# A change to a kernel

A Trainium2 kernel in Tile. Each change is traced through the code before it is run; then its result is given, and at the end why.

## The inputs

From the reference program:

~~~python
D_MODEL = 1024
BATCH = 1
SEQ = 512
DEPTH = 1
CHUNK = 64
EPS = 1e-6
A_HEADS = 8
A_DK = 128
A_DV = 128
A_QK = A_HEADS * A_DK
A_V = A_HEADS * A_DV
CONV_W = 4
CONV_CH = 2 * A_QK + A_V
B_HEADS = 8
B_DK = 128
B_DV = 128
B_K = B_HEADS * B_DK
B_V = B_HEADS * B_DV
IN_SPLITS = (A_QK, A_QK, A_V, A_HEADS, A_HEADS, A_V, B_K, B_V, B_K, B_V, D_MODEL, D_MODEL)
IN_WIDTH = 3 * A_QK + 2 * A_V + 2 * A_HEADS + 2 * B_K + 2 * B_V + 2 * D_MODEL
N_KEYS = 128
N_EXPERTS = N_KEYS * N_KEYS
P_HEADS = 8
P_DKEY = 256
P_DHALF = P_DKEY // 2
P_TOPK = 16
P_TOKEN_BLOCK = 128
kernel_name = 'hybrid_gdn_hgrn2_peer_block'
_drawn_inputs = setup_inputs
def setup_inputs(seed: int = 0) -> dict:
    key = jax.random.key(seed)
    ks = jax.random.split(key, 20)
    def nrm(k, shape, scale):
        return jax.random.normal(k, shape, jnp.float32) * scale
    x = nrm(ks[0], (BATCH, SEQ, D_MODEL), 1.0)
    norm1 = 1.0 + nrm(ks[1], (DEPTH, D_MODEL), 0.02)
    w_in = nrm(ks[2], (DEPTH, D_MODEL, IN_WIDTH), D_MODEL ** -0.5)
    conv_a = nrm(ks[3], (DEPTH, CONV_W, CONV_CH), CONV_W ** -0.5)
    a_log = jnp.log(jax.random.uniform(ks[4], (DEPTH, A_HEADS), jnp.float32, 1.0, 16.0))
    dt = jnp.exp(jax.random.uniform(ks[5], (DEPTH, A_HEADS), jnp.float32, math.log(1e-3), math.log(1e-1)))
    dt_bias = dt + jnp.log(-jnp.expm1(-dt))
    a_onorm = 1.0 + nrm(ks[6], (DEPTH, A_DV), 0.02)
    b_lower_bound = 1.0 + nrm(ks[7], (DEPTH + 1, B_K), 0.1)
    b_onorm = 1.0 + nrm(ks[8], (DEPTH, B_DV), 0.02)
    w_branch_a = nrm(ks[9], (DEPTH, A_V, D_MODEL), A_V ** -0.5)
    w_branch_b = nrm(ks[10], (DEPTH, B_V, D_MODEL), B_V ** -0.5)
    w_out = nrm(ks[11], (DEPTH, D_MODEL, D_MODEL), D_MODEL ** -0.5)
    norm2 = 1.0 + nrm(ks[12], (DEPTH, D_MODEL), 0.02)
    w_pq = nrm(ks[13], (DEPTH, D_MODEL, P_HEADS * P_DKEY), D_MODEL ** -0.5)
    sub_keys = nrm(ks[14], (DEPTH, 2, P_HEADS, N_KEYS, P_DHALF), P_DHALF ** -0.5)
    expert_u = nrm(ks[15], (DEPTH, N_EXPERTS, D_MODEL), D_MODEL ** -0.5)
    expert_v = nrm(ks[16], (DEPTH, N_EXPERTS, D_MODEL), P_HEADS ** -0.5)
    final_norm = 1.0 + nrm(ks[17], (D_MODEL,), 0.02)
    return {'x': x, 'norm1': norm1, 'w_in': w_in, 'conv_a': conv_a, 'a_log': a_log,
            'dt_bias': dt_bias, 'a_onorm': a_onorm, 'b_lower_bound': b_lower_bound,
            'b_onorm': b_onorm, 'w_branch_a': w_branch_a, 'w_branch_b': w_branch_b,
            'w_out': w_out, 'norm2': norm2, 'w_pq': w_pq, 'sub_keys': sub_keys,
            'expert_u': expert_u, 'expert_v': expert_v, 'final_norm': final_norm}
def setup_inputs(seed=0):
    import zlib
    import numpy as np
    out = dict(_drawn_inputs(seed))
    spreads = {}
    factors = {'a_onorm': 40.328,
     'b_lower_bound': 5.023,
     'b_onorm': 42.051,
     'final_norm': 23.588,
     'norm2': 14.812}
    for name, (base, spread) in spreads.items():
        noise = np.random.default_rng([zlib.crc32(name.encode()), seed]).standard_normal(out[name].shape)
        drawn = base * np.exp(spread * noise) if base else spread * noise
        out[name] = jnp.asarray(drawn.astype(out[name].dtype))
    for name, factor in factors.items():
        out[name] = (out[name] * factor).astype(out[name].dtype)
    return out
~~~

## The kernel

This version passes the check below. Parts that the changes do not touch are left out, as marked.

~~~python
import math
import numpy as np
from contextlib import ExitStack
import concourse.bass as bass
import concourse.tile as tile
from concourse import mybir
from concourse._compat import with_exitstack
F32 = mybir.dt.float32
F32R = mybir.dt.float32r
I32 = mybir.dt.int32
U32 = mybir.dt.uint32
U8 = mybir.dt.uint8
BF16 = mybir.dt.bfloat16
F16 = mybir.dt.float16
AF = mybir.ActivationFunctionType
OP = mybir.AluOpType
AX = mybir.AxisListType
PSUM = bass.MemoryType.PSUM
P = 128
T = 512
D = 1024
DC = D // P
H = 8
NC_ = T // P
NL = 7
EPS = 1e-6
NEG = -1e30
OFF = dict(a_q=0, a_k=1024, a_v=2048, a_beta=3072, a_alpha=3080, a_gate=3088, b_f=4112, b_i=5136,
           b_q=6160, b_gate=7184, g_a=8208, g_b=9232)
UW = 128
HEAD = ("a_k", "a_q", "b_q", "a_v", "b_f", "b_i", "b_gate", "a_gate")
ND = 384
NT = ND // P
NX = 16
NM = ND - NX
KP = 16
TB = 8
TS = 32
NPRE = 30
GSCALE = 32768.0
ABUF = 3
SUBN = 5
RB = dict(a_k=2, a_q=2, a_v=2, a_gate=2, b_f=2, b_q=2, b_i=2, b_gate=2)
WB = 3
PLB = 2
MMB = 2
G_UNITS = [(k, j) for k in ("g_a", "g_b") for j in range(8)]
GSPREAD = (4, 0, 1, 1, 0, 1, 0, 0)
NPROJ = 64 + 14
CT = 64
TAIL = 2
EARLY = 2
GPOS = 2
BIAS = (-600, -100, -50, 0, 0)
C4 = 4
NTWO = 4
SC1 = 9
W1 = 7
LB = 8
SC2 = 12
ACCV = (1, 2, 3, 4, 5, 6, 7)
HC = 8
HLIST = 17
DECODE = {1: (0, 1), 3: (2, 3), 5: (4, 5), 6: (6,)}
HEND = 3
HSTEP = 4
NDMA = 4
LISTS = (10, 26)
HSTART = 18
GPS = 4
ROWB = 5
LEAD = 3
LAG = 2
GB = 4
R1 = 2.66
R2 = 1.05
NCAND = 50
START = (16, 24, 29, 33, 36, 38, 40)
def unit_list():
    us = [(k, h) for h in range(8) for k in HEAD]
    us += [(k, j) for k in ("g_a", "g_b", "w_a", "w_b") for j in range(8)]
    us += [("w_out", j) for j in range(8)]
    us += [("w_pq", j) for j in range(16)]
    return us
UNITS = {u: i for i, u in enumerate(unit_list())}
def cmaj(v):
    return np.ascontiguousarray(v.reshape(-1, P).T)
def layout(inp):
    mats = {k: (inp["w_in"][0], o) for k, o in OFF.items()}
    mats["w_a"] = (inp["w_branch_a"][0], 0)
    mats["w_b"] = (inp["w_branch_b"][0], 0)
    mats["w_out"] = (inp["w_out"][0], 0)
    mats["w_pq"] = (inp["w_pq"][0], 0)
    wu = np.empty((len(UNITS), P, DC, UW), np.float32)
    for (k, j), i in UNITS.items():
        m, o = mats[k]
        wu[i] = m[:, o + j * UW:o + (j + 1) * UW].reshape(DC, P, UW).transpose(1, 0, 2)
    a = {}
    a["xT"] = np.ascontiguousarray(inp["x"][0].T.reshape(DC, P, T).transpose(1, 0, 2))
    a["wu"] = wu
    wab = inp["w_in"][0][:, OFF["a_beta"]:OFF["a_gate"]]
    a["wab"] = np.ascontiguousarray(wab.reshape(DC, P, 16).transpose(1, 0, 2))
    a["convw"] = np.ascontiguousarray(inp["conv_a"][0].reshape(4, 24, P).transpose(2, 1, 0))
    a["vecs"] = np.ascontiguousarray(np.concatenate(
        [cmaj(inp["norm1"][0]), cmaj(inp["norm2"][0]), cmaj(inp["final_norm"]),
         cmaj(inp["b_lower_bound"][0]), cmaj(inp["b_lower_bound"][1]),
         cmaj(inp["a_onorm"][0]), cmaj(inp["b_onorm"][0])], axis=1))
    a["subk"] = np.ascontiguousarray(inp["sub_keys"][0].transpose(3, 1, 0, 2).reshape(P, 16, P))
    a["norm2"] = np.ascontiguousarray(inp["norm2"][0])
    a["fnorm"] = np.ascontiguousarray(inp["final_norm"])
    u = inp["expert_u"][0]
    for k in ("u", "v"):
        e = inp["expert_" + k][0].reshape(P, P, D)
        a["e" + k] = np.ascontiguousarray(e.transpose(1, 0, 2)).reshape(P * P, D)
    a["eut"] = np.ascontiguousarray(u.reshape(P, P, DC, P).transpose(1, 3, 2, 0))
    a["rows"] = np.ascontiguousarray(np.concatenate([inp["a_log"], inp["dt_bias"]], axis=0))
    return a
class Flow:
    def __init__(self, nc):
        self.nc, self.pos = nc, 0
        self.eng, self.ready, self.used, self.slots, self.last = {}, {}, {}, {}, {}
        self.dma, self.ln = 0.0, False
        self.rounded, self.held = False, []
    def keys(self, ap):
        if hasattr(ap, "bass_ap"):
            ap = ap.bass_ap
        elif not hasattr(ap, "tensor"):
            return []
        if ap.tensor.space != bass.MemoryType.SB or not hasattr(ap.tensor, "tag"):
            return [(ap.tensor.name, 0)]
        dims = [list(d) for d in ap.ap]
        lo = ap.offset % dims[0][0] if dims[0][0] else ap.offset
        hi = lo + sum(max(d[0], 0) * (d[1] - 1) for d in dims[1:])
        return [(ap.tensor.name, q) for q in range(lo // 128, hi // 128 + 1)]
# ... lines 135 to 226 left out
    def wait(self, src, dst):
        if src == dst:
            return {"DVE": 127, "Pool": 96}.get(src, 0)
        return 900 if src == "dma" else 270 if dst == "PE" else 70 if src == "Pool" else 140 if src == "Activation" else 197
    def when(self, tiles):
        at = 0.0
# ... lines 233 to 244 left out
    def pe(self):
        return self.eng.get("PE", 0.0)
@with_exitstack
def build(ctx, tc, I, O):
    nc = tc.nc
    cst = ctx.enter_context(tc.tile_pool(name="cst", bufs=1))
    def mm(o, l, r, start=True, stop=True):
        nc.tensor.matmul(o, l, r, start=start, stop=stop)
    def act(o, i, f, **kw):
        nc.scalar.activation(o, i, f, **kw)
    vec, gps, pe = nc.vector, nc.gpsimd, nc.tensor
    def in_order(start):
        last = {}
        for ins in nc.cur_bb.bb.instructions[start:]:
            prev = last.get(ins.engine)
            if prev is not None:
                tc.add_manual_dep(ins, prev.name, mybir.DependencyInfo(
                    mybir.DependencyClass.NoSync, mybir.DependencyReason.DATA), reason="order")
            last[ins.engine] = ins
    mark = len(nc.cur_bb.bb.instructions)
    nc.scalar.preload_act_table_set("exp_and_others")
    vecs = cst.tile([P, 42], F32, name="vecs")
    nc.scalar.dma_start(vecs, I["vecs"])
    n1, n2, nf = vecs[:, 0:8], vecs[:, 8:16], vecs[:, 16:24]
    bl0, bl1 = vecs[:, 24:32], vecs[:, 32:40]
    aon, bon = vecs[:, 40:41], vecs[:, 41:42]
    convw = cst.tile([P, 24, 4], F32, name="convw")
    nc.scalar.dma_start(convw, I["convw"])
    rows = cst.tile([P, 2, 8], F32, name="rows")
    nc.scalar.dma_start(rows, I["rows"].partition_broadcast(P))
    ident = cst.tile([P, P], F32, name="ident")
    identb = cst.tile([P, P], BF16, name="identb")
    ut = cst.tile([P, P], F32, name="ut")
    neg = cst.tile([P, P], BF16, name="neg")
    ones2 = cst.tile([P, 2], F32, name="ones2")
    vec.memset(ones2, 1.0)
    onesm = cst.tile([P, P], F32, name="onesm")
    vec.memset(onesm, 1.0)
    mhalf = cst.tile([P, 32], F32, name="mhalf")
    vec.memset(mhalf, -0.5)
    sel32 = cst.tile([P, 32], BF16, name="sel32")
    sel4 = cst.tile([P, 4], BF16, name="sel4")
    id16 = cst.tile([32, 16, 16], F32, name="id16")
    minv = cst.tile([P, 16], F32, name="minv")
    idl = cst.tile([P, 32], F32, name="idl")
    mh = cst.tile([P, 5, NC_ * 16], U8, name="mh")
    lb2 = cst.tile([P, 8], F32, name="lb2")
    oml2 = cst.tile([P, 8], F32, name="oml2")
    noml2 = cst.tile([P, 8], F32, name="noml2")
    ci = cst.tile([P, P], I32, name="ci")
    ri = cst.tile([P, P], I32, name="ri")
    si = cst.tile([P, 32], I32, name="si")
    gps.iota(ci, pattern=[[1, P]], base=0, channel_multiplier=0)
    gps.iota(ri, pattern=[[0, P]], base=0, channel_multiplier=1)
# ... lines 299 to 306 left out
    i16 = cst.tile([32, 16, 16], F32, name="i16")
    gps.iota(i16, pattern=[[1, 16], [-1, 16]], base=0, channel_multiplier=0, allow_small_or_imprecise_dtypes=True)
    vec.tensor_scalar(id16, i16, 0.0, None, OP.is_equal)
    def late_constants(ini):
        mx = ini.tile([P, 8], F32, name="mx")
        e0 = ini.tile([P, 8], F32, name="e0")
        e1 = ini.tile([P, 8], F32, name="e1")
        vec.tensor_tensor(mx, bl0, bl1, OP.max)
        vec.tensor_tensor(e0, bl0, mx, OP.subtract)
        vec.tensor_tensor(e1, bl1, mx, OP.subtract)
        yield
        act(e0, e0, AF.Exp)
# ... lines 319 to 334 left out
        vec.tensor_scalar(rl, ri[:, 0:32], 31, None, OP.bitwise_and)
        vec.tensor_tensor(ge, rl, ci[:, 0:32], OP.is_gt)
        vec.tensor_tensor(le, rl, ci[:, 0:32], OP.is_lt)
        vec.tensor_tensor(idl, rl, ci[:, 0:32], OP.is_equal)
        vec.tensor_tensor(xi, rl, ci[:, 0:32], OP.bitwise_xor)
        for l in range(5):
            vec.tensor_scalar(sh, xi, l, None, OP.logical_shift_right)
            vec.tensor_scalar(lv, sh, 1, None, OP.is_equal)
            s = 1 << l
            if l == 4:
                vec.scalar_tensor_tensor(hv, lv, -1.0, ge, OP.mult, OP.mult)
                vec.tensor_copy(minv, hv[:, 0:16])
            vec.tensor_tensor(lv, lv, le, OP.mult)
            half = lv.rearrange("p (n u s) -> p n u s", u=2, s=s)[:, :, 1, :]
            for c in range(NC_):
                vec.tensor_copy(mh[:, l, c * 16:(c + 1) * 16].rearrange("p (n s) -> p n s", s=s), half)
    def rsq(out, ss, scale):
        n = out.shape[1]
        gps.tensor_scalar(out, ss, scale, EPS, OP.mult, OP.add)
        gps.tensor_tensor(out, out, mhalf[:, 0:n], OP.pow)
    def parts3(dst, src, scr):
        vec.tensor_copy(dst[:, 0, :], src)
        vec.tensor_tensor(scr, src, dst[:, 0, :], OP.subtract)
        vec.tensor_copy(dst[:, 1, :], scr)
        vec.tensor_tensor(dst[:, 2, :], scr, dst[:, 1, :], OP.subtract)
    dram = ctx.enter_context(tc.tile_pool(name="dram", bufs=1, space=bass.MemoryType.DRAM))
    x2D = dram.tile([T // P, P, D], F32, name="x2D")
    sgD = dram.tile([2, DC, P, T], F32, name="sgD")
    obD = dram.tile([H, P, T], F32, name="obD")
    gD = dram.tile([T // TS, P, P, TS], F32, name="gD")
    hxD = dram.tile([NX, D], F32, name="hxD")
    st1 = ctx.enter_context(ExitStack())
    x2pool = st1.enter_context(tc.tile_pool(name="x2pool", bufs=1))
    ogA = x2pool.tile([P, H, T], F32, name="ogA")
    x2T = ogA
    acc = x2pool.tile([P, T], F32, name="acc")
    wpool = st1.enter_context(tc.tile_pool(name="wpool", bufs=3))
    hpool = st1.enter_context(tc.tile_pool(name="hpool", bufs=1))
    hhi = hpool.tile([P, DC, T], F32R, name="hhi")
    hlo = hpool.tile([P, DC, T], F32R, name="hlo")
    st2 = st1.enter_context(ExitStack())
    def unscaled(src, g, c):
        act(hhi[:, c, :], src[:, c, :], AF.Copy, scale=g[:, c:c + 1])
        vec.scalar_tensor_tensor(hlo[:, c, :], src[:, c, :], g[:, c:c + 1], hhi[:, c, :].bitcast(F32), OP.mult, OP.subtract)
    def sumsq(src, c, pool, tag, bufs, eng=vec):
        sq = acc if c == 0 else pool.tile([P, T], F32, tag=tag, name="sq", bufs=bufs)
        act(sq, src[:, c, :], AF.Square)
        if c:
            eng.tensor_tensor(acc, acc, sq, OP.add)
    r4 = cst.tile([P, NC_], F32, name="r4")
    def token_scales(sums):
        for tt in range(NC_):
            mm(sums[:, 2 * tt:2 * tt + 2], acc[:, tt * P:(tt + 1) * P], ones2)
        vec.tensor_scalar(r4, sums[:, 0:8:2], 1.0 / D, EPS, OP.mult, OP.add)
        gps.tensor_tensor(r4, r4, mhalf[:, 0:NC_], OP.pow)
    def spread_scales(r, pool):
        rd = pool.tile([P, NC_, P], F32, tag="tmpP", name="rd", bufs=3)
        for tt in range(NC_):
            vec.tensor_scalar(rd[:, tt, :], ident, r4[:, tt:tt + 1], None, OP.mult)
            mm(r[:, tt * P:(tt + 1) * P], onesm, rd[:, tt, :])
    def scaled(src, g, c, r, t):
        vec.scalar_tensor_tensor(t, src[:, c, :], g[:, c:c + 1], r, OP.mult, OP.mult)
        return t
    def resplit(c, t):
        act(hhi[:, c, :], t, AF.Copy)
        (gps if c % 2 else vec).tensor_tensor(hlo[:, c, :], t, hhi[:, c, :].bitcast(F32), OP.subtract)
    hm = (hhi, hlo)
    ps = st2.enter_context(tc.tile_pool(name="ps", bufs=1, space=PSUM))
    order = []
    for h in range(H):
        us = [(k, h) for k in HEAD]
        for i in range(sum(GSPREAD[:h]), sum(GSPREAD[:h + 1])):
            us.insert(GPOS, G_UNITS[i])
        order += us
    order += G_UNITS[sum(GSPREAD):]
    order += [(k, j) for k in ("w_a", "w_b", "w_out") for j in range(DC)]
    N0 = len(order)
    for u in range(16):
        order.append(("w_pq", u))
        if u and u % 2 == 0 or u == 15:
            order.append(("u", (u - 1) // 2))
    order += [("u", b) for b in range(HC, NPRE)]
    raws, wts = {}, {}
    def w_load(src):
        raw = wpool.tile([P, DC, UW], F32, tag="wraw", name="wraw")
        nc.sync.dma_start(raw, src)
        return raw
    def w_split(raw, eng=gps):
        hi = wpool.tile([P, DC, UW], F32R, tag="whi", name="whi")
        lo = wpool.tile([P, DC, UW], F32R, tag="wlo", name="wlo")
        act(hi, raw, AF.Copy)
        if eng is None:
            act(lo, hi.bitcast(F32), AF.Copy, scale=-1.0)
            gps.dma_start(out=lo, in_=raw, accum_op=OP.add)
        else:
            eng.tensor_tensor(lo, raw, hi.bitcast(F32), OP.subtract)
        return hi, lo
    def w_raw(n):
        if n < len(order):
            kind, j = order[n]
            raws[n] = w_load(I["eut"][j] if kind == "u" else I["wu"][UNITS[kind, j]])
    def w_cut(n):
        if n < len(order):
            wts[n] = w_split(raws.pop(n), vec if n < 2 else gps if n < N0 + NDMA else None)
    def piece(p, w, c, m):
        whi, wlo = w
        mm(p, whi[:, c, :], m[0][:, c, :], c == 0, False)
        mm(p, wlo[:, c, :], m[0][:, c, :], False, False)
        mm(p, whi[:, c, :], m[1][:, c, :], False, c == DC - 1)
    def pst(tag, bufs, shape=(P, T)):
        return ps.tile(list(shape), F32, tag=tag, name=tag, bufs=bufs)
    flow = Flow(nc)
    with ExitStack() as ph:
        sb = ph.enter_context(tc.tile_pool(name="sb", bufs=1))
        def sbt(tag, bufs=1, shape=(P, T), dt=F32):
            return sb.tile(list(shape), dt, tag=tag, name=tag, bufs=bufs)
        xT = ogA
        raws[0] = wpool.tile([P, DC, UW], F32, tag="wraw", name="wraw")
        for c in range(DC):
            if c in (0, 2):
                cs = slice(2 * c, 2 * c + 4)
                nc.sync.dma_start(raws[0][:, cs, :], I["wu"][UNITS[order[0]]][:, cs, :])
            nc.sync.dma_start(xT[:, c, :], I["xT"][:, c, :])
        for n in range(1, 3):
            w_raw(n)
        wabr = sbt("wabr", 1, (P, DC, 16))
        nc.scalar.dma_start(wabr, I["wab"])
        pbuf = [sbt(f"P{s}", 1, (P, NC_, s)) for s in (32, 64)]
        beta, nbeta, nG, kds, gl, beG = [sbt(n, 1, (P, NC_, H)) for n in ("beta", "nbeta", "nG", "kds", "gl", "beG")]
        GT = sbt("GT", 1, (96, P), BF16)
        aT = sbt("aT")
        nbB = sbt("nbB", 1, (32, 16, H))
        bD = dram.tile([NC_, P, H], F32, name="bD")
        LD = [dram.tile([NC_, 16512], F32, name=f"LD{i}") for i in range(2)]
        XD = [dram.tile([NC_, 16512], F32, name=f"XD{i}") for i in range(2)]
        XTD = [dram.tile([NC_, 16512], F32, name=f"XTD{i}") for i in range(2)]
        def dfull(t):
            return t[:, 0:P * P].rearrange("c (i j) -> i c j", j=P)
        def ddiag(t):
            return t.rearrange("c k -> (c k)").rearrange("(b x) -> b x", x=2064)[:, 0:2048].rearrange(
                "b (i j) -> b i j", j=P)[:, :, 0:16]
        csl = [slice(c * P, (c + 1) * P) for c in range(NC_)]
        keep = sbt("keep")
        res = {}
        free = {k: 0 for k in HEAD}
        def drop(kind):
            free[kind] += 1
        def c3(t):
            return t.rearrange("p (c k) -> p c k", k=P)
        def bcc(t):
            return t[:, :, None].to_broadcast([P, NC_, P])
        def transpose4(src, pt, n=NC_):
            for c in range(n):
                pe.transpose(pt[:, csl[c]], src[:, csl[c]], ident)
            return pt
        def stat(pt, key):
            ss = sbt(key, 2, (P, NC_))
            for c in range(NC_):
                j = sbt("junk", 2, (P, P))
                act(j, pt[:, csl[c]], AF.Square, accum_out=ss[:, c:c + 1])
            return ss
        def setup():
            yield []
            wabh = sbt("wabh", 1, (P, DC, 16), F32R)
            wabl = sbt("wabl", 1, (P, DC, 16), F32R)
            act(wabh, wabr, AF.Copy)
            vec.tensor_tensor(wabl, wabr, wabh.bitcast(F32), OP.subtract)
            pab = pst("mC", 1)
            yield [wabl, hlo, pab]
            for c in range(DC):
                mm(pab[0:16, :], wabh[:, c, :], hhi[:, c, :], c == 0, False)
                mm(pab[0:16, :], wabl[:, c, :], hhi[:, c, :], False, False)
                mm(pab[0:16, :], wabh[:, c, :], hlo[:, c, :], False, c == DC - 1)
            abT = sbt("tmpA", 2)[0:16]
            vec.tensor_copy(abT, pab[0:16, :])
# ... lines 510 to 528 left out
            def fl(t):
                return t.rearrange("p c h -> p (c h)")
# ... lines 531 to 543 left out
            ptb = ps.tile([P, P], BF16, tag="mC", name="trb", bufs=1)
# ... lines 545 to 557 left out
        def branch_a1(h):
# ... lines 559 to 585 left out
            LT, AT = sbt("LT", 2), sbt("AT", 2)
# ... lines 587 to 636 left out
        def branch_a2(h):
# ... lines 638 to 640 left out
            X, XT = sbt("X"), sbt("XT")
# ... lines 642 to 695 left out
            S = None
            pvs = pst("mC", 1, (P, 4, P))
            def fresh(c):
                pv = pvs[:, c % 2 * 2:c % 2 * 2 + 2, :]
                mm(pv[:, 0, :], XT[:, csl[c]], vb[:, csl[c]], True, c == 0)
                return pv
            for c in range(NC_):
# ... lines 703 to 714 left out
                if c < NC_ - 1:
# ... lines 716 to 720 left out
                    S = S2
# ... lines 722 to 734 left out
        def branch_b(h):
# ... lines 736 to 739 left out
            def v4(t, s):
                return t.rearrange("p (n u s) -> p n u s", u=2, s=s)
            def level(l):
# ... lines 743 to 747 left out
                vec.tensor_tensor(z.rearrange("p (n s) -> p n s", s=2 * s), b.rearrange("p (n s) -> p n s", s=2 * s),
                                  ref.to_broadcast([P, n, 2 * s]), OP.subtract)
                act(z4[:, :, 0, :], z4[:, :, 0, :], AF.Exp, scale=-1.0)
                act(z4[:, :, 1, :], z4[:, :, 1, :], AF.Exp)
# ... lines 752 to 807 left out
            S = None
            for c in range(NC_):
# ... lines 810 to 817 left out
                if c < NC_ - 1:
# ... lines 819 to 823 left out
                    S = S2
# ... lines 825 to 834 left out
        def consume(kind, h, p):
            bufs = RB.get(kind)
            if kind in ("a_k", "a_q", "a_v"):
                ci = {"a_q": 0, "a_k": 8, "a_v": 16}[kind] + h
                t, y = sbt(kind, bufs), sbt("tmpP", 3)
                act(y, p, AF.Copy, scale=convw[:, ci, 3:4])
                act(t, p, AF.Copy)
                for k in (1, 2, 3):
                    yield
                    vec.scalar_tensor_tensor(y[:, k:], t[:, :T - k], convw[:, ci, 3 - k:4 - k], y[:, k:], OP.mult, OP.add)
                s = sbt("tmpP", 3)
                act(s, y, AF.Tanh)
                yield
                vec.scalar_tensor_tensor(t, s, 1.0, y, OP.add, OP.mult)
            elif kind in ("a_gate", "b_q"):
                t, y = sbt(kind, bufs), sbt("tmpP", 3)
                act(y, p, AF.Copy, scale=0.5)
                act(t, p, AF.Tanh, scale=0.5)
                yield
                vec.scalar_tensor_tensor(t, t, 1.0, y, OP.add, OP.mult)
            elif kind == "b_f":
                kT, lf, b = sbt("b_f", bufs), sbt("tmpP", 3), sbt("b", bufs)
                act(kT, p, AF.Tanh, scale=0.5)
                act(lf, kT, AF.Ln, scale=oml2[:, h:h + 1], bias=lb2[:, h:h + 1])
                yield
                vec.tensor_scalar(kT, kT, noml2[:, h:h + 1], oml2[:, h:h + 1], OP.mult, OP.add)
                yield
                vec.tensor_tensor_scan(b, keep, lf, 0.0, OP.mult, OP.add)
                t = kT, b
            elif kind == "b_i":
                t = sbt("b_i", bufs)
                act(t, p, AF.Copy)
            elif kind == "b_gate":
                t = sbt("b_gate", bufs)
                act(t, p, AF.Tanh, scale=0.5)
                yield
                vec.tensor_scalar(t, t, 1.0, bon, OP.add, OP.mult)
            else:
                t = sbt("tmpP", 3)
                act(t, p, AF.Tanh, scale=0.5)
                nc.sync.dma_start(sgD["ab".index(kind[-1]), h], t)
                return
            res[kind, h] = t
        def rescaled(kind, h, p):
            t = sbt("tmpA", 2)
            vec.tensor_tensor(t, p, rs, OP.mult)
            yield from consume(kind, h, t)
        def chain(branch):
            for h in range(H):
                yield from branch(h)
        def allowed(kind, h):
            return kind not in HEAD or free[kind] >= h + 1 - RB[kind]
        def projections():
            def some():
                while late:
                    if next(late[0], True) is None:
                        return
                    late.pop(0)
            for n, (kind, h) in list(enumerate(order[:NPROJ]))[NF:]:
                while not allowed(kind, h):
                    some()
                    yield [None]
                p = pst("mm", MMB)
                yield [wts[n][0], wts[n][1], p]
                w_raw(n + 3)
                w_cut(n + WB - 1)
                for c in range(DC):
                    piece(p, wts[n], c, hm)
                    some()
                    if n < NF + NTWO:
                        some()
                    if c < DC - 1:
                        yield []
                wts.pop(n)
                late.append(consume(kind, h, p))
                if n >= NPROJ - 1:
                    while late:
                        some()
        NF = 5
        for t in pbuf:
            gps.memset(t, 0.0)
        gps.memset(keep, 1.0)
        gps.memset(keep.rearrange("p (c k) -> p c k", k=P)[:, :, 0:1], 0.0)
        first = [pst("iv", 1, (P, 2, NC_, 64)).rearrange("p a b c -> p (a b c)"), pst("poB", 1),
                 pst("pl", PLB), pst("pl", PLB), pst("mm", MMB)]
        lbs = late_constants(sb)
        def squares(c):
            sumsq(xT, c, sb, "tmpP", 3, vec if c in ACCV else gps)
        raw = raws.pop(0)
        wts[0] = [wpool.tile([P, DC, UW], F32R, tag="w" + k, name="w" + k) for k in ("hi", "lo")]
        for c in range(DC):
            if c in (0, 2):
                cs = slice(2 * c, 2 * c + 4)
                act(wts[0][0][:, cs, :], raw[:, cs, :], AF.Copy)
                vec.tensor_tensor(wts[0][1][:, cs, :], raw[:, cs, :], wts[0][0][:, cs, :].bitcast(F32), OP.subtract)
            unscaled(xT, n1, c)
            piece(first[0], wts[0], c, hm)
            if c == W1:
                w_cut(1)
        w_cut(2)
        w_raw(3)
        sums = pst("mA", 1)
        r = pst("mC", 1)
        rs = sbt("tmpB", 3)
        t = None
        for k in range((NF - 1) * DC):
            n, c = 1 + k // DC, k % DC
            if n > NF - 3:
                c, n = divmod(k - (NF - 3) * DC, 2)
                n += NF - 2
            piece(first[n], wts[n], c, hm)
            if k < DC:
                squares(k)
            if k >= LB:
                next(lbs, None)
            if k == SC1:
                token_scales(sums)
                w_cut(3)
                w_raw(4)
            if k == SC2:
                spread_scales(r, sb)
                act(rs, r, AF.Copy)
                late = [rescaled(*order[n], first[n]) for n in range(NF)]
                pair = late.pop(0), late.pop(0)
                late.insert(0, late.pop())
                next(pair[0])
                w_cut(4)
                w_raw(5)
                next(pair[0])
                for _ in range(8):
                    for g in pair:
                        next(g, None)
            if n == NF - 1:
                t2 = scaled(xT, n1, c, rs, sbt("tmpP", 3))
                if c:
                    resplit(c - 1, t)
                t = t2
            if n == NF - 1 and c == 0:
                w_cut(5)
                w_raw(6)
        resplit(DC - 1, t)
        w_cut(6)
        w_raw(7)
        for n in range(NF):
            wts.pop(n)
        chains = [[g, [], i] for i, g in enumerate((setup(), chain(branch_a2), chain(branch_a1), chain(branch_b), projections()))]
        def at(needs):
            tiles = []
            for t in needs:
                t = res.get(t) if isinstance(t, (tuple, str)) else t
                if t is None:
                    return None
                tiles += list(t) if isinstance(t, tuple) else [t]
            return flow.when(tiles)
        for ch in chains:
            ch[1] = next(ch[0])
        flow.note()
        while chains:
            best = None
            for k, ch in enumerate(chains):
                when = at(ch[1])
                if when is not None:
                    when = max(when, flow.pe()) + BIAS[ch[2]]
                    if best is None or when < best[0]:
                        best = when, ch
            best[1][1] = next(best[1][0], None)
            if best[1][1] is None:
                chains.remove(best[1])
            flow.note()
            for ch in chains:
                if ch[1] == [None]:
                    ch[1] = next(ch[0])
    with ExitStack() as ph:
        sb = ph.enter_context(tc.tile_pool(name="sb2", bufs=1))
        def sbt(tag, bufs=1, shape=(P, T), dt=F32):
            return sb.tile(list(shape), dt, tag=tag, name=tag, bufs=bufs)
        mA = sbt("mA", 1, (P, DC, T))
        mhi = sbt("mhi", 1, (P, DC, T), F32R)
        mlo = sbt("mlo", 1, (P, DC, T), F32R)
        ohi = sbt("ohi", 1, (P, DC, T), F32R)
        olo = sbt("olo", 1, (P, DC, T), F32R)
        def split(src, hi, lo, eng=vec):
            act(hi, src, AF.Copy)
            eng.tensor_tensor(lo, src, hi.bitcast(F32), OP.subtract)
        sgs, xrs = {}, {}
        def early(n):
            kind, j = order[n]
            if kind in ("w_a", "w_b"):
                sgs[n] = sbt("sg", 3)
                nc.sync.dma_start(sgs[n], sgD["ab".index(kind[-1]), j])
            elif kind == "w_out":
                xrs[n] = sbt("xr", 3)
                nc.sync.dma_start(xrs[n], I["xT"][:, j, :])
        def take(n, kind, j, p):
            if kind[0] == "g":
                t = sbt("sg", 3)
                act(t, p, AF.Tanh, scale=0.5)
                nc.sync.dma_start(sgD["ab".index(kind[-1]), j], t)
            elif kind == "w_a":
                vec.scalar_tensor_tensor(mA[:, j, :], sgs.pop(n), 1.0, p, OP.add, OP.mult)
            elif kind == "w_b":
                sg = sgs.pop(n)
                vec.scalar_tensor_tensor(sg, sg, 1.0, p, OP.add, OP.mult)
                vec.tensor_tensor(sg, sg, mA[:, j, :], OP.add)
# ... lines 1039 to 1044 left out
        last, obs = None, {}
        for n in range(NPROJ, N0):
            kind, j = order[n]
            if kind == "w_a" and j == 0:
                for c in range(DC):
                    obs[c] = sbt("ob", DC)
                    nc.sync.dma_start(obs[c], obD[c])
            w_raw(n + 3)
            w_cut(n + WB - 1)
            early(n + 2)
            if last is not None:
# ... lines 1056 to 1058 left out
            for c in range(DC):
                piece(p, wts[n], c, m)
                if order[n + 1] == ("w_a", 0):
                    split(ogA[:, c, :], ohi[:, c, :], olo[:, c, :], gps if c % 2 else vec)
                if kind == "w_a" and j == 1:
                    split(obs.pop(c), hhi[:, c, :], hlo[:, c, :], gps if c % 2 else vec)
            wts.pop(n)
            last = n, kind, j, p
        take(*last)
    st2.close()
    hk = ctx.enter_context(tc.tile_pool(name="hk", bufs=1))
    h2g = hk.tile([P, D], F32, name="h2g")
    eidx = hk.tile([P, H * KP], I32, name="eidx")
    gg = hk.tile([P, H * KP], F32, name="gg")
    ex = hk.tile([P, H * KP], I32, name="ex")
    eidx2 = hk.tile([P, KP], I32, name="eidx2")
    gg2 = hk.tile([P, KP], F32, name="gg2")
    selx = hk.tile([P, P], F32, name="selx")
    hext = hk.tile([P, NPRE - 10, ND], F32, name="hext")
    slots = [hext[:, i, :] for i in range(NPRE - 10)]
    gps.memset(hext[:, :, NM:ND], 0.0)
    slots += [x2T.rearrange("p c t -> p (c t)")[:, i * ND:(i + 1) * ND] for i in range(10)]
    psh = ctx.enter_context(tc.tile_pool(name="psh", bufs=2, space=PSUM))
    def u_mm(uh, ul, p=None, part=(0, 3 * DC)):
        p = psh.tile([P, ND], F32, tag="h", name="h") if p is None else p
        for i in range(*part):
            c, k = divmod(i, 3)
            mm(p[:, 0:NM], (uh, ul, uh)[k][:, c, :], (hhi, hhi, hlo)[k][:, c, 0:NM], i == 0, i == 3 * DC - 1)
        return p
    def u_act(b, p):
        act(slots[b % NPRE][:, 0:NM], p[:, 0:NM], AF.Gelu)
    def i_next(n):
        w_raw(n + 3)
        w_cut(n + 2)
        return wts.pop(n)
    MW = 8704
    stage = hk.tile([P, MW], F32, name="stage")
    def cut(o, n, i=0):
        return stage[:, o + i * n:o + (i + 1) * n]
    hps = {}
    def h_mm(b, part=(0, 3 * DC)):
        if part[0] == 0:
            hps[b] = None, i_next(order.index(("u", b)))
        p, w = hps[b]
        hps[b] = u_mm(*w, p, part), w
    def h_act(b):
        if b in hps:
            u_act(b, hps.pop(b)[0])
    with ExitStack() as ph:
        rt = ph.enter_context(tc.tile_pool(name="rt", bufs=1))
        def rtile(tag, shape, dt=F32, bufs=1):
            return rt.tile([P] + list(shape), dt, tag=tag, name=tag, bufs=bufs)
        def top16(cols):
            for src, scr, val, idx in cols:
                vec.max(val[:, 0:8], src)
            for src, scr, val, idx in cols:
                vec.max_index(idx[:, 0:8], val[:, 0:8], src)
            for src, scr, val, idx in cols:
                vec.match_replace(scr, val[:, 0:8], src, -3.0e38)
            for src, scr, val, idx in cols:
                vec.max(val[:, 8:16], scr)
            for src, scr, val, idx in cols:
                vec.max_index(idx[:, 8:16], val[:, 8:16], scr)
        NTT = T // P
# ... lines 1123 to 1129 left out
        def decode(hs):
            m = len(hs) * NTT
            def row(tag, bufs=1):
                return rtile("%s%d" % (tag, m), (m, KP), BF16, bufs)
            pos, af, bf = row("pos"), row("af", 2), row("bf", 2)
            vec.tensor_copy(pos, bi[:, hs[0]:hs[0] + len(hs)].rearrange("p h t k -> p (h t) k"))
            vec.tensor_scalar(af, pos, float(NCAND - 9), 0.0, OP.subtract, OP.max)
            vec.tensor_tensor(bf, pos, af, OP.subtract)
            last = 0
            for st in START + (NCAND - 8,):
# ... lines 1140 to 1142 left out
                if st in START:
                    vec.scalar_tensor_tensor(af, pos, float(st), af, OP.is_ge, OP.add)
                vec.tensor_tensor(bf, bf, step, OP.subtract)
                last = st
            return {h: (af[:, i * NTT:(i + 1) * NTT], bf[:, i * NTT:(i + 1) * NTT]) for i, h in enumerate(hs)}
        def match(h, w, pf):
            tib = cut(6144, 512, 2 * w + h % 2).bitcast(BF16).rearrange("p (t k a) -> p t k a", k=KP, a=16)
            act(tib, ti[:, w, h, :, :, None].to_broadcast([P, NTT, KP, 16]), AF.Copy)
            oh = rtile("oh%d" % w, (NTT, 16, KP), BF16, 2)
            vec.tensor_tensor(oh, pf[:, :, None, :].to_broadcast([P, NTT, 16, KP]),
                              io16[:, None, :, :].to_broadcast([P, NTT, 16, KP]), OP.is_equal)
            return oh, tib
        def weigh(m, eng):
            eng.tensor_tensor(m[0], m[0], m[1], OP.mult)
        def total(h, w, m, eng):
            oh, n = m[0], 8
            while n > 1:
                eng.tensor_tensor(oh[:, :, 0:n, :], oh[:, :, 0:n, :], oh[:, :, n:2 * n, :], OP.add)
                n //= 2
            eng.tensor_tensor(key[w][:, :, h, :], oh[:, :, 0, :], oh[:, :, 1, :], OP.add)
        with ExitStack() as p2:
            ps = p2.enter_context(tc.tile_pool(name="ps3", bufs=1, space=PSUM))
            sb = p2.enter_context(tc.tile_pool(name="sb3", bufs=1))
# ... lines 1166 to 1168 left out
            def scores_mm(u):
                qT = qts.pop(u)
                pt = ps.tile([P, T], F32, tag="mB", name="sc", bufs=1)
                for tt in range(NTT):
                    mm(pt[:, tt * P:(tt + 1) * P], qT[:, tt * P:(tt + 1) * P], subk[:, u, :])
                scs[u] = cut(5120, T, u % 2)
                act(scs[u], pt, AF.Copy)
            def scores(u):
                h, w = divmod(u, 2)
                if u not in scs:
                    scores_mm(u)
                sc = scs.pop(u)
                if w == 0:
                    tvs[h] = rtile("tv", (2, NTT, KP), bufs=2)
                top16([(sc[:, tt * P:(tt + 1) * P], rtile("scr", (P,), bufs=4), tvs[h][:, w, tt, :], ti[:, w, h, tt, :])
                       for tt in range(NTT)])
            first = [ps.tile([P, T], F32, tag=k, name=k, bufs=2) for k in ("tr", "mm", "mm")]
            sums = ps.tile([P, 8], F32, tag="tr", name="sums", bufs=2)
            r = ps.tile([P, T], F32, tag="mB", name="r", bufs=1)
            w_raw(N0 + 3)
            w_cut(N0 + 2)
            nc.sync.dma_start(subk, I["subk"])
            nc.sync.dma_start(h2g, I["norm2"].partition_broadcast(P))
            for u in range(3):
                for c in range(DC):
                    piece(first[u], wts[N0 + u], c, hm)
                    if u == 0 and c == 4:
                        token_scales(sums)
                        gps.iota(io16, pattern=[[1, 16], [0, 16]], base=0, channel_multiplier=0,
                                 allow_small_or_imprecise_dtypes=True)
                        gps.iota(iov, pattern=[[1, P], [0, 2]], base=0, channel_multiplier=0,
                                 allow_small_or_imprecise_dtypes=True)
                        w_raw(N0 + 4)
                        w_cut(N0 + 3)
                    if u == 1 and c == 1:
                        spread_scales(r, sb)
                        rs = rtile("rs", (T,))
                        act(rs, r, AF.Copy)
                if u == 1:
                    for k in range(2):
                        qts[k] = cut(4096, T, k)
                        vec.tensor_tensor(qts[k], first[k], rs, OP.mult)
                    scores_mm(0)
            t = None
            for c in range(DC):
                t2 = scaled(x2T, n2, c, rs, cut(6144, T, c % 4))
                if c:
                    resplit(c - 1, t)
                t = t2
                if c == C4:
                    w_raw(N0 + 5)
                    w_cut(N0 + 4)
                if c == 5:
                    scores_mm(1)
            resplit(DC - 1, t)
            xo = [None]
            def residual(i):
                tt, q = divmod(i, 2)
                if q == 0:
                    xo[0] = sb.tile([P, D], F32, tag="xo", name="xo", bufs=2)
                pt = ps.tile([P, T], F32, tag="tr", name="tr", bufs=2)
# ... lines 1230 to 1234 left out
                if i == 2 * NT - 1:
                    t = sb.tile([P, D], F32, tag="xo", name="hx", bufs=2)
# ... lines 1237 to 1241 left out
            def queries(n, u):
                if u < 3:
                    if u == 2:
                        qts[u] = cut(4096, T, u % 2)
                        vec.tensor_tensor(qts[u], first[u], rs, OP.mult)
                    wts.pop(n)
                    return
                w = i_next(n)
                p = ps.tile([P, T], F32, tag="mm", name="mm", bufs=2)
# ... lines 1251 to 1254 left out
            def pairs(h):
# ... lines 1256 to 1268 left out
                top16([(cand[:, tt, :], rtile("scr2", (NCAND,), bufs=4), bv[:, h, tt, :], bi[:, h, tt, :])
                       for tt in range(NTT)])
            for n, (kind, j) in list(enumerate(order))[N0:]:
                if kind == "u":
                    if j >= HC:
# ... lines 1274 to 1300 left out
            def fill(n=1):
                for _ in range(n):
                    if nxt[0] < HSTART:
                        h_mm(nxt[0])
                        h_act(nxt[0] - 1)
                        nxt[0] += 1
# ... lines 1307 to 1331 left out
        rt = ph.enter_context(tc.tile_pool(name="rt2", bufs=1))
        ps = ph.enter_context(tc.tile_pool(name="ps4", bufs=1, space=PSUM))
        def lists(tt):
            pt = ps.tile([P, 4, P], F32, tag="tr", name="tr", bufs=1)
# ... lines 1336 to 1346 left out
            act(g2[:, 0, :], pt[:, 2, :], AF.Copy, scale=GSCALE)
            vec.scalar_tensor_tensor(g2[:, 1, :], pt[:, 2, :], GSCALE, g2[:, 0, :], OP.mult, OP.subtract)
            return it, g2
        NS = NM // TB
        chosen, hots = {}, {}
        parts = {}
        def factors(n):
            tt, t0 = divmod(n * CT, P)
            it, g2 = chosen[tt]
            CP = CT // 2
            hi = rtile("hi", (CP, 16, 2), F16, bufs=2)
            lg = rtile("lg", (3, CP, 8, 2), F16, bufs=2)
            lo = lg[:, 2]
            def pair(src, m):
                return src.rearrange("p (n u) -> p n u", u=2)[:, :, None, :].to_broadcast([P, CP, m, 2])
            def hot(o, src, vals, m):
                vec.tensor_tensor(o, pair(src[:, t0:t0 + CT], m), vals[:, None, :, :].to_broadcast([P, CP, m, 2]), OP.is_equal)
            hot(hi, it[:, 1, :], iov[:, 0:P:8, :], 16)
            hot(lo, it[:, 2, :], iov[:, 0:8, :], 8)
            for q in range(2):
                vec.tensor_tensor(lg[:, q], lo, pair(g2[:, q, t0:t0 + CT], 8), OP.mult)
            parts[n] = hi, lg
        def one_hots(s):
# ... lines 1370 to 1374 left out
            TP = TB // 2
            A = rtile("A", (TP, P, 2), F16, bufs=ABUF)
# ... lines 1377 to 1387 left out
        def spread(s):
# ... lines 1389 to 1392 left out
            for t in range(0, TB, 4):
                pg = ps.tile([P, 4, P], F32, tag="g", name="g", bufs=GPS)
# ... lines 1395 to 1400 left out
            if (t0 + TB) % TS == 0 or s == NS - 1:
                n = 16 if s == NS - 1 else P
                nc.scalar.dma_start(gD[t0 // TS][:, 0:n], gt[0][:, 0:n])
        vec.tensor_tensor(ga, bv, bv[:, :, :, 0:1].to_broadcast([P, H, NTT, KP]), OP.subtract)
        act(ga, ga, AF.Exp)
        sm = rtile("sm", (H, NTT))
# ... lines 1407 to 1450 left out
    with ExitStack() as ph:
        ps = ph.enter_context(tc.tile_pool(name="ps5", bufs=1, space=PSUM))
        sb = ph.enter_context(tc.tile_pool(name="sb5", bufs=1))
        def sbt(tag, shape, dt=F32, bufs=2):
            return sb.tile([P] + list(shape), dt, tag=tag, name=tag, bufs=bufs)
        py = [ps.tile([P, T], F32, tag="y%d" % i, name="y%d" % i, bufs=1) for i in range(2 * NT)]
# ... lines 1457 to 1460 left out
        NA = ND // TS
        NK = H * KP + KP
        def gather(k):
            r = sbt("row", (D,), bufs=ROWB)
            kk = k % NK
            at = eidx[:, kk:kk + 1] if kk < H * KP else eidx2[:, kk - H * KP:kk - H * KP + 1]
            gps.indirect_dma_start(out=r, out_offset=None, in_=I["eu" if k < NK else "ev"],
                                   in_offset=bass.IndirectOffsetOnAxis(ap=at, axis=0))
            return r
# ... lines 1470 to 1484 left out
        NU = P - NPRE
        def quota(i):
            if i <= 0:
                return 0
            n = min(i, NU)
            return min(2 * NK, int(n * R1) + int(math.ceil(max(i - NU, 0) * R2)))
        vraw, uraw, gbs, vs, ws, us, hp, rws = {}, {}, {}, {}, {}, {}, {}, {}
        def g_load(i, eng):
            if i % GB == 0:
                gb = cut(3072, NA * GB * TS, i // GB % 2).rearrange("p (a n t) -> p a n t", n=GB, t=TS)
                eng.dma_start(gb.rearrange("p a n t -> p a (n t)"),
                              gD[0:NA, :, i:i + GB, :].rearrange("a p n t -> p a (n t)"))
                gbs[i // GB] = gb
        def v_load(i):
            if i < P - TAIL:
                vraw[i] = cut(0, D, i % 3)
            else:
                vraw[i] = wpool.tile([P, DC, UW], F32, tag="wraw", name="wraw").rearrange("p a b -> p (a b)")
            nc.sync.dma_start(vraw[i], I["ev"][i * P:(i + 1) * P, :])
        def y_part(i, tt, q):
            (vh, vl), (wh, wl) = vs[i], ws[i]
            o, ts_, ds_ = py[2 * tt + q], slice(tt * P, (tt + 1) * P), slice(q * T, (q + 1) * T)
            mm(o, wh[:, ts_], vh[:, ds_], i == 0, False)
            mm(o, wh[:, ts_], vl[:, ds_], False, False)
            mm(o, wl[:, ts_], vh[:, ds_], False, i == P - 1)
        def y_mm(i):
            for tt in range(NT):
                for q in range(2):
                    y_part(i, tt, q)
            vs.pop(i), ws.pop(i)
        def prep(m, between=None):
# ... lines 1516 to 1520 left out
            else:
                vh, vl, w = [wpool.tile([P, DC, UW], F32R, tag=k, name=k).rearrange("p a b -> p (a b)")
# ... lines 1523 to 1532 left out
            if m < NU:
                us[m] = w_split(uraw.pop(m), vec)
            if between is not None:
                consume(between, rws.pop(between))
            vec.tensor_tensor(wl, hg, wh.bitcast(F32), OP.subtract)
            vec.tensor_tensor(vl, vr, vh.bitcast(F32), OP.subtract)
            vs[m], ws[m] = (vh, vl), (wh, wl)
        xr = {}
        def x_load(tt):
            xr[tt] = sbt("row", (D,), bufs=ROWB)
            nc.sync.dma_start(xr[tt], x2D[tt])
        halves = [slice(0, T), slice(T, D)]
        def norm(tt, before=None):
            r, ss, rs = xr[tt], cut(8448, 2, tt), cut(8456, 1, tt)
            for q, ds_ in enumerate(halves):
                vec.tensor_tensor(r[:, ds_], r[:, ds_], yg[:, ds_] if tt == NT else py[2 * tt + q], OP.add)
# ... lines 1549 to 1551 left out
                if q == 0:
                    if tt != NT - 1:
                        gps.tensor_tensor(r[:, ds_], r[:, ds_], fn[:, ds_], OP.mult)
                    gps.tensor_scalar(ss[:, 0:1], ss[:, 0:1], D * EPS, None, OP.add)
            gps.tensor_tensor(rs, ss[:, 0:1], ss[:, 1:2], OP.add)
            gps.tensor_tensor(rs, rs, mhalf[:, 0:1], OP.pow)
            if tt == NT - 1:
                finish(before)
                for ds_ in halves:
                    vec.tensor_tensor(r[:, ds_], r[:, ds_], fn[:, ds_], OP.mult)
        def finish(tt):
            r, rs = xr[tt], cut(8456, 1, tt)
            for q, ds_ in enumerate(halves):
                if q == 0:
                    act(r[:, ds_], r[:, ds_], AF.Copy, scale=rs)
                elif tt != NT - 1:
                    vec.scalar_tensor_tensor(r[:, ds_], r[:, ds_], rs, fn[:, ds_], OP.mult, OP.mult)
                else:
                    vec.tensor_scalar(r[:, ds_], r[:, ds_], rs, None, OP.mult)
                (nc.scalar if tt == NT - 1 and q == 0 else nc.sync).dma_start(O["out"][tt * P:(tt + 1) * P, ds_], r[:, ds_])
        for i in range(-LEAD, P):
# ... lines 1573 to 1620 left out
        before = NT
# ... lines 1622 to 1631 left out
_INS = ["xT", "wu", "wab", "convw", "vecs", "subk", "norm2", "fnorm", "eu", "ev", "eut", "rows"]
def kernel(**inputs):
    import concourse.bacc as bacc
    from concourse.bass_utils import run_bass_kernel_spmd
    arrays = layout({k: np.asarray(v) for k, v in inputs.items()})
    nc = bacc.Bacc("TRN2", target_bir_lowering=False, num_devices=1)
    I = {k: nc.dram_tensor(k, arrays[k].shape, mybir.dt.from_np(arrays[k].dtype), kind="ExternalInput").ap() for k in _INS}
    O = {"out": nc.dram_tensor("out", (T, D), F32, kind="ExternalOutput").ap()}
    with tile.TileContext(nc) as tc:
        build(tc, I, O)
    r = run_bass_kernel_spmd(nc, [arrays], core_ids=[0])
    return r.results[0]["out"].reshape(1, T, D)
~~~

## The check

Each version is built for the chip and then run in the instruction-level simulator with its race detector on. The run must end, and the outputs must be finite and agree with the reference within bounds. A version can fail by a data race, a semaphore race, a deadlock, NaN or inf, wrong values, a read of memory that it has not written, or a refusal by the build. The simulator fills memory that was never written with NaN and refuses most reads of bytes that still belong to an earlier tile. Tile gives a tile its slot at its first write; tiles of one tag take their slots in the order in which the code first writes them, while other ready work may be reordered; a deadlock over slots is found when the kernel is built.

## Change 1, to the kernel above

~~~diff
--- before.py
+++ after.py
@@ -65,6 +65,7 @@
 HEND = 3
 HSTEP = 4
 NDMA = 4
+NF = 5
 LISTS = (10, 26)
 HSTART = 18
 GPS = 4
@@ -395,9 +396,9 @@
     def scaled(src, g, c, r, t):
         vec.scalar_tensor_tensor(t, src[:, c, :], g[:, c:c + 1], r, OP.mult, OP.mult)
         return t
-    def resplit(c, t):
+    def resplit(c, t, engs=(vec, gps)):
         act(hhi[:, c, :], t, AF.Copy)
-        (gps if c % 2 else vec).tensor_tensor(hlo[:, c, :], t, hhi[:, c, :].bitcast(F32), OP.subtract)
+        engs[c % 2].tensor_tensor(hlo[:, c, :], t, hhi[:, c, :].bitcast(F32), OP.subtract)
     hm = (hhi, hlo)
     ps = st2.enter_context(tc.tile_pool(name="ps", bufs=1, space=PSUM))
     order = []
@@ -435,7 +436,7 @@
             raws[n] = w_load(I["eut"][j] if kind == "u" else I["wu"][UNITS[kind, j]])
     def w_cut(n):
         if n < len(order):
-            wts[n] = w_split(raws.pop(n), vec if n < 2 else gps if n < N0 + NDMA else None)
+            wts[n] = w_split(raws.pop(n), vec if n < NF + 2 else gps if n < N0 + NDMA else None)
     def piece(p, w, c, m):
         whi, wlo = w
         mm(p, whi[:, c, :], m[0][:, c, :], c == 0, False)
@@ -910,7 +911,6 @@
                 if n >= NPROJ - 1:
                     while late:
                         some()
-        NF = 5
         for t in pbuf:
             gps.memset(t, 0.0)
         gps.memset(keep, 1.0)
@@ -945,12 +945,15 @@
             piece(first[n], wts[n], c, hm)
             if k < DC:
                 squares(k)
+            if k == 6:
+                w_cut(3)
+                w_raw(4)
             if k >= LB:
                 next(lbs, None)
             if k == SC1:
                 token_scales(sums)
-                w_cut(3)
-                w_raw(4)
+                w_cut(4)
+                w_raw(5)
             if k == SC2:
                 spread_scales(r, sb)
                 act(rs, r, AF.Copy)
@@ -958,21 +961,18 @@
                 pair = late.pop(0), late.pop(0)
                 late.insert(0, late.pop())
                 next(pair[0])
-                w_cut(4)
-                w_raw(5)
                 next(pair[0])
-                for _ in range(8):
-                    for g in pair:
-                        next(g, None)
             if n == NF - 1:
                 t2 = scaled(xT, n1, c, rs, sbt("tmpP", 3))
                 if c:
-                    resplit(c - 1, t)
+                    resplit(c - 1, t, (vec, vec))
                 t = t2
+                for g in pair:
+                    next(g, None)
             if n == NF - 1 and c == 0:
                 w_cut(5)
                 w_raw(6)
-        resplit(DC - 1, t)
+        resplit(DC - 1, t, (vec, vec))
         w_cut(6)
         w_raw(7)
         for n in range(NF):
~~~

### Trace

1. The hunks in order.
- a. `NF = 5` becomes a module constant.
- b. `resplit` gains `engs=(vec, gps)`; it touches `hhi`, `hlo`, `t`.
- c. `w_cut` splits units 2 to 6 on VectorE instead of GpSimd; tags `wraw`, `whi`, `wlo`, 3 slots each.
- d. The local `NF = 5` goes.
- e. `w_cut(3)`, `w_raw(4)` move from k=9 to k=6; `w_cut(4)`, `w_raw(5)` move from k=12 to k=9.
- f. The eight-round drain of `pair` leaves k=12; one round now follows each `scaled`/`resplit` trip; tags `tmpP` (3 slots), `tmpA` (2), `a_k`, `a_q`; PSUM `first[0]`, `first[1]`.
- g. The in-loop and final `resplit` use `(vec, vec)`.

2. Hunks a, d. The value is unchanged, and `w_cut` and `projections` both resolve the global. Hunk b: `engs[c % 2]` gives `gps` for odd c, as before, for the later caller. Hunks c, g: `tensor_tensor` subtract on VectorE, SBUF operands from partition 0, output F32R; legal for the engine, and the instruction has the same operands as the even-c form.

3. The k loop. k=0..7: n=1; k=8..15: n=2. For k≥16 `divmod(k-16, 2)` gives k=16 (n=3,c=0), k=17 (4,0), k=18 (3,1), k=19 (4,1), up to k=31 (4,7). The block `n == NF - 1` runs eight times, at k=17,19,…,31.

4. Hunk e. Do the dictionary keys exist? `raws[3]` is loaded before the loop and popped at k=6; `raws[4]` is loaded at k=6 and popped at k=9; `raws[5]` is loaded at k=9 and popped at k=17. All present.
Is there a slot cycle on `whi`/`wlo`? `wts[3]` takes the slot of `wts[0]`, whose readers all precede the loop. `wts[4]` takes that of `wts[1]`, last read at k=7. `wts[5]` takes that of `wts[2]` (k=15). The pieces k≤7 depend on `unscaled` and `w_cut(1)` only, so the release arrives regardless of what follows. `raws[4]` needs the slot of `raws[1]`, cut at c=7; `raws[5]` that of `raws[2]`, cut before the loop. No cycle here.

5. Hunk f, the generators. `order[0..4]` with four inserts at position 2 for h=0: `a_k`, `a_q`, then `g_a` 3, 2, 1. `pair` is therefore `a_k` and `a_q` of head 0. Their `consume` branch has yields at k'=1,2,3 and one after the Tanh.
- next 1: `t = sbt("tmpA", 2)` multiply, `y = tmpP` written, `a_k` tile written.
- next 2: conv tap 1. next 3: tap 2.
- next 4: tap 3, `s = sbt("tmpP", 3)`, `act(s, y, AF.Tanh)`.
- next 5: `vec.scalar_tensor_tensor(t, s, 1.0, y, ...)` reads s and y; `res` is set.
`pair[0]` gets two nexts at k=12 and eight later; `pair[1]` gets eight. Both finish before the chains start, so `res` is filled.

6. The `tmpP` writes in code order, tag of pool `sb`. Squares for c=1..7 die at their adds. `rd` is written and read at k=12. `late_constants` lines are partly left out; the printed tiles there carry no `tmpP` tag. Then:
- k=12: y0 written (`a_k`), tap 1. Live: y0.
- k=17, c=0: `scaled` writes T0; no resplit. Round 1: `pair[0]` next 3; `pair[1]` next 1 writes y1. Live: y0, T0, y1, which is all 3 slots.
- k=19, c=1: `scaled(xT, n1, c, rs, sbt("tmpP", 3))` writes T1, a fourth tile.

7. Can any of the three be released before T1 is written?
- T0 is read by `resplit(0, t, ...)`: `act(hhi[:, 0, :], t)` and the VectorE subtract. In code these come after T1's write, yet they do not depend on T1 by data. They overwrite `hhi[:, 0, :]`, which needs pieces k=16, 17 finished; those need only `wts[3]`, `wts[4]`. Ready work may be reordered, so T0 can be freed first, and T1 takes its slot.
- The function `in_order` would forbid that, but no printed line calls it; a call may sit in omitted lines. If it covered this region, the subtract would be pinned behind T1's write on VectorE and the cycle would close here already, since y0 and y1 cannot be freed either (next step).

8. Continue on the favourable schedule. After T1 is written the live set is y0, y1, T1. Round 2 (k=19): `pair[0]` next 4 writes s0; `pair[1]` next 2. Write order for the tag: y0, T0, y1, T1, s0, T2, T3, s1, …
- s0 needs a slot. y0 is read by the Tanh that writes s0, and later by next 5, so it stays. y1 stays until s1 is written and read, and s1 comes after s0 in tag order. T1 is freed by `resplit(1)`, traced at k=21, which needs pieces k=18, 19 to have read `hhi[:, 1, :]`. Those pieces need only weights and the unscaled `hhi`/`hlo`; they do not depend on s0. With reordering T1 is freed, s0 takes the slot.
- Live y0, y1, s0. T2 needs a slot: `pair[0]` next 5 (traced after T2's write at k=21) depends only on s0, y0 and the `a_k` tile, and frees both.
- Rounds for `pair[1]`: next 3 at k=21, next 4 at k=23 (s1), next 5 at k=25. Live y1, T2, T3, then s1: T2 is freed by `resplit(2)`, which precedes it in code. T4 at k=25: y1, T3, s1 live; `resplit(3)` or next 5 must again be hoisted. From k=27 only two tiles are live.
So the build succeeds only if later-written instructions are hoisted three or four times past one blocked on a slot.

9. Is hoisting available? The earlier version never exceeds three: y0, y1, s0 live, then s1 is written in round 4... by hand: `pair[0]` is two nexts ahead; round 1: p0 next 3, p1 next 1; round 2: p0 next 4 (s0; live y0, y1, s0); round 3: p0 next 5 frees two; round 4: s1. The `scaled` loop holds two. It is valid in strict program order, so it gives no proof of hoisting. The kernel defines `mark` at the top of `build` together with `in_order`, and its `Flow` model orders emission by hand; `mark` has no printed use, and the call site is left out, as are the `Flow` lines. The printed definition chains every instruction since `start` per engine. The direction of the edge matches program order. With `in_order(mark)` applied over this phase, T1's write precedes the `resplit(0)` subtract on VectorE, which is the last reader of T0: a certain cycle. Without it, the stated rule allows reordering and step 8 holds.

10. Values. `resplit(c-1)` is traced after pieces (3,c-1), (4,c-1), so `first[3]`, `first[4]` still see unscaled data; Tile orders the overwrite. The `tmpA` order is pair[0], pair[1], then `late`, each released after two ScalarE copies. `first[1]` is read later than before, which delays the `poB` slot.

11. Weighing. Steps 2 to 5 and 10 close. The fault found is four live `tmpP` tiles in code order against 3 slots at k=19 (y0, T0, y1, T1), again at s0, T2 and T4. The printed lines show a way out only through repeated hoisting, while the kernel carries a helper and a start mark whose purpose is to pin each engine to code order. The forecast is a slot deadlock found at build; a pass remains possible if that pinning does not cover this phase.

Verdict before the run: it deadlocks (chance of passing: 27 in 100).

### Result

The version deadlocked.

~~~text
DeadlockException: Deadlock detected!
Tile tmpP_381 (needed by I-382, InstTensorScalarPtr from kernel.py::397) is waiting for a slot of tag 'tmpP' (without tag= or offset=, a tile's tag is its name) of pool 'sb' (bufs=3); all of that tag's slots are held by tmpP_341, tmpP_360, tmpP_366.
If the tiles on a line above must be live at the same time, raise bufs= for their tag or give some of them another tag.
  line 1640, in kernel: with tile.TileContext(nc) as tc:
~~~

## Trying a fix

Step 7 found it: `tmpP_381` is T1, `I-382` its write at line 397, and `tmpP_341`, `tmpP_360`, `tmpP_366` are y0, T0, y1. Likely code order is pinned. The repair must keep three live: `resplit` before `scaled`, one generator at a time; more slots would cost SBUF.

~~~diff
--- before.py
+++ after.py
@@ -964,10 +964,8 @@
                 next(pair[0])
             if n == NF - 1:
-                t2 = scaled(xT, n1, c, rs, sbt("tmpP", 3))
                 if c:
                     resplit(c - 1, t, (vec, vec))
-                t = t2
-                for g in pair:
-                    next(g, None)
+                t = scaled(xT, n1, c, rs, sbt("tmpP", 3))
+                next(pair[0 if c < 3 else 1], None)
             if n == NF - 1 and c == 0:
                 w_cut(5)
~~~

In strict code order the live set peaks at y0, T1, s0, then y0, s0, T2, and later T6, y1, s1, then y1, s1, T7: never four. `pair[0]` needs three more steps and `pair[1]` five, exactly the eight trips, so both entries of `res` are set. No tile or slot is added. The remaining risk is a second fault, perhaps from changed times in `Flow` reordering the chains over left-out lines. Chance of passing: 85 in 100.

The patched version passed the check.

The pass bears out the slot count; the patched version was not run on a chip. The patch cures the fault, giving up the write of each `scaled` tile ahead of the previous `resplit` and the interleaving of the two generators. "The repair must keep three live" is too strong: the message itself also offers more slots or another tag. "Likely code order is pinned" guessed at the left-out `in_order` call. No other printed place needs mending.

## Why change 1 failed

By the rule given with the check, tiles of one tag are first written in code order, and a last reader traced after a blocked write on the same engine frees its slot for that write only if it is moved ahead. Before the change, the drain of `pair` ended at k=12, before the first `scaled` tile: at most three live tiles, then two. That order needed no reader to be moved.

On a chip. The build stops while the instructions are being ordered, so no program exists and nothing reaches a chip.

The trace in hindsight. Step 6 decided it: its list of writes already has T1 as a fourth tile against three slots.

Step 10 is false in "each released after two ScalarE copies": the `g_a` units in `late` read their `tmpA` tile once, in a Tanh.

Step 7's "T0 can be freed first, and T1 takes its slot" did not happen. The build stopped at T1, so step 8's schedule was not reached. The later overfills at s0, T2 and T4 are absent from the patched version. Step 11 undercounts at T2: in code order five tiles are live there (y0, y1, T1, s0, T2), not four.

Steps 7, 9 and 11 weighed an `in_order` call that is not printed. The result settles that T0's last reader was not moved ahead of T1's write, but not what prevented it.

To carry over. When a change moves first writes or last reads of tiles of one pool tag, list that tag's first writes and last reads in code order and compare the live count with `bufs`. Do not rely on a later-traced reader being moved ahead to free a slot unless the code shows that nothing orders it after the blocked write.
